# A change to a kernel

A Trainium2 kernel in raw Bass. Each change is traced through the code before it is run; then its result is given, and at the end why.

## The inputs

From the reference program:

~~~python
D_MODEL = 1024
BATCH = 1
SEQ = 512
DEPTH = 2
N_HEADS = 16
N_KV_HEADS = 4
HEAD_DIM = 64
GROUP = N_HEADS // N_KV_HEADS
ATTN_WIDTH = N_HEADS * HEAD_DIM
KV_WIDTH = N_KV_HEADS * HEAD_DIM
WINDOW = 128
BLOCK = 128
ATTN_IN = 2 * ATTN_WIDTH + 2 * KV_WIDTH
POOL_WIDTH = D_MODEL
POOL_WINDOWS = (2, 4, 8, 16)
N_POOL_GROUPS = len(POOL_WINDOWS)
POOL_GC = POOL_WIDTH // N_POOL_GROUPS
POOL_IN = 2 * POOL_WIDTH
N_MIXERS = 2
N_A = (DEPTH + 1) // 2
N_B = DEPTH // 2
EPS = 1e-6
CHUNK = 64
Q_BLOCK = 128
ROPE_THETA = 10000.0
SB_HEAD_DIM = 64
SB_WIDTH = D_MODEL // 2
SB_HEADS = SB_WIDTH // SB_HEAD_DIM
DF_HEAD_DIM = 64
DF_WIDTH = D_MODEL - SB_WIDTH
DF_HEADS = DF_WIDTH // (2 * DF_HEAD_DIM)
MIX_WIDTH = SB_WIDTH + DF_WIDTH
PROJ_WIDTH = 3 * SB_WIDTH + 3 * DF_WIDTH
D_FF = 4 * D_MODEL
_drawn_inputs = setup_inputs
def setup_inputs(seed=0):
    out = dict(first_inputs(seed))
    for name, value in second_inputs(seed + 1).items():
        if name != "x":
            out[name + "_2"] = value
    return out
def setup_inputs(seed=0):
    import zlib
    import numpy as np
    out = dict(_drawn_inputs(seed))
    spreads = {}
    factors = {'attn_sinks': 8.0,
     'attn_norm_2': 4.056,
     'subln_norm_2': 7.766,
     'lam_q2_2': 8.0,
     'mlp_norm_2': 3.682,
     'final_norm_2': 2.845}
    for name, (base, spread) in spreads.items():
        noise = np.random.default_rng([zlib.crc32(name.encode()), seed]).standard_normal(out[name].shape)
        drawn = base * np.exp(spread * noise) if base else spread * noise
        out[name] = __import__('jax').numpy.asarray(drawn.astype(out[name].dtype))
    for name, factor in factors.items():
        out[name] = (out[name] * factor).astype(out[name].dtype)
    return out
~~~

## The kernel

This version passes the check below. Parts that the changes do not touch are left out, as marked.

~~~python
import math
from contextlib import ExitStack
import concourse.bass as bass
from concourse import mybir
F32 = mybir.dt.float32
F32R = mybir.dt.float32r
BF16 = mybir.dt.bfloat16
ALU = mybir.AluOpType
ACT = mybir.ActivationFunctionType
P = 128
EPS = 1e-6
NEG = -1e30
class Tally:
    def __init__(self):
        self.n = {}
    def take(self, name, k=1):
        before = self.n.get(name, 0)
        self.n[name] = before + k
        return before
def make_plan(depth):
    tally = Tally()
    def slot(kind, j, results, **more):
        return dict(kind=kind, j=j, t=tally.take("t"), r=tally.take("r", results), n=results, steps=[], **more)
# ... lines 24 to 96 left out
def build(nc, x, norm_g, attn_w_in, attn_sinks, attn_w_out, pool_w_in, pool_w_mix, pool_scale,
          pool_w_out, final_g, w_in_2, w_o_2, attn_norm_2, subln_norm_2, lam_q1_2, lam_k1_2,
          lam_q2_2, lam_k2_2, mlp_norm_2, w_ff1_2, w_ff2_2, final_norm_2, rope_table, out):
    S, D = x.shape[1], x.shape[2]
    KT = D // P
    NB = S // P
    DEPTH = w_in_2.shape[0]
    FF = w_ff1_2.shape[2]
    BLOCKS = FF // D
    plan = make_plan(DEPTH)
    LAST_T = plan["tiles"]
    NS = S + NB
    POOL_W = (2, 4, 8, 16)
    PAD = max(POOL_W)
    ZOFF = {3: 0, 2: 512, 0: 896, 1: 1024}
    CHUNKS = [(0, 512, [3]), (512, 512, [2, 0]), (1024, 256, [1])]
    G_NORM, G_FINAL, G_SCALE, G_ATTN, G_MLP, G_LAST, G_SUB = 0, 16, 24, 32, 48, 64, 72
    GROWS = G_SUB + DEPTH
    G_MID = GROWS
    with ExitStack() as ctx:
        def sb(name, shape, dt=F32, c=ctx):
            return c.enter_context(nc.sbuf_tensor(name, shape, dt))
        def sem(name):
            return ctx.enter_context(nc.semaphore(name))
        xT = sb("xT", [P, KT, S])
        XH, XL = sb("XH", [P, KT, S], F32R), sb("XL", [P, KT, S], F32R)
        MH, ML = sb("MH", [P, KT, S], F32R), sb("ML", [P, KT, S], F32R)
        operands = {"X": (XH, XL), "M": (MH, ML)}
        raw = sb("raw", [P, 2, KT * 256])
        WH, WL = sb("WH", [P, 4, KT * P], F32R), sb("WL", [P, 4, KT * P], F32R)
# ... lines 127 to 144 left out
        rstd, res_rstd, nt = sb("rstd", [P, NS]), sb("res_rstd", [P, NS]), sb("nt", [P, NS])
# ... lines 146 to 148 left out
        U = ctx.enter_context(nc.psum_tensor("U", [P, 2, 512], F32))
        Z = ctx.enter_context(nc.psum_tensor("Z", [P, 1536], F32))
        PP = ctx.enter_context(nc.psum_tensor("PP", [P, 2, 512], F32))
        O = ctx.enter_context(nc.psum_tensor("O", [P, 512], F32))
# ... lines 153 to 156 left out
        kd = sb("kd", [P, 4, S], c=a0)
# ... lines 158 to 168 left out
        keys, queries, values = (sb(n, [P, 4, S], c=a2) for n in ("keys", "queries", "values"))
        qk = {"dfk": keys, "dfq": queries, "dfv": values, "sbk": keys, "sbq": queries, "sbv": values}
        cs = sb("cs", [P, 2, S], c=a2)
# ... lines 172 to 182 left out
        cs_landed, rope_shifted, rope_done = sem("cs_landed"), sem("rope_shifted"), sem("rope_done")
        psum_done, result_taken = sem("psum_done"), sem("result_taken")
# ... lines 185 to 217 left out
        NORMS = 3 + 2 * DEPTH
        MID = 2
# ... lines 220 to 222 left out
        def raw_view(t):
            k = 4 if t in wo_tiles else 8
            n = 4 * 256 // k
            return raw[:, t // 2 % 2, :].rearrange("p (k n) -> p k n", k=k)[:, :, n * (t % 2):n * (t % 2) + n], k
        def w_slot(w, t, k):
            return w[:, t % 4, :].rearrange("p (k n) -> p k n", k=k)
        def x_bank(kt):
            return [U[:, 0, :], U[:, 1, :], PP[:, 0, :], PP[:, 1, :], O[:], Z[:, 512:1024], Z[:, 1024:1536], U[:, 1, :]][kt]
        def y_bank(m):
            return [PP[:, 0, :], PP[:, 1, :], O[:], Z[:, 0:512], Z[:, 1024:1536], U[:, 0, :], U[:, 1, :], PP[:, 0, :]][m]
        def rev(ap, z0, z1):
            return ap[:, z0:z1][:, ::-1]
        def rows(w, c0, n=256):
            return w[:, c0:c0 + n].rearrange("(k p) n -> p k n", p=P)
# ... lines 237 to 268 left out
        def _(sp):
            for s in range(NB):
                sp.dma_start(xin[:, s, :], x[0, s * P:(s + 1) * P, :]).then_inc(in_landed, 16)
                if s:
                    dst, src = gains[3 + s]
                    sp.dma_start(dst, src).then_inc(gains_landed, 16)
            pairs, layers = pair_sources()
            def load(p, src, phase, parity):
                if phase is not None:
                    sp.wait_ge(lo_done, phase)
                k = src.shape[1]
                dst = raw[:, parity, :].rearrange("p (k n) -> p k n", k=k)
                sp.dma_start(dst, src).then_inc(raw_landed[parity], 16)
            p = 0
            for src in pairs[:2]:
# ... lines 284 to 307 left out
        def _(pool):
# ... lines 309 to 332 left out
            for s in range(NORMS):
# ... lines 334 to 355 left out
                if s in (2, 4):
                    before = [w for w in plan["pool"] if w["kind"] == "out"][0]["r"] if s == 2 else plan["ff", 0][1]
                    pool.wait_ge(result_taken, before)
                    pool.dma_start(cs[:], rope_table).then_inc(cs_landed, 16)
                if s:
                    pool.wait_ge(z_done, all_stats[s - 1 if s <= MID else s]["zd"] + 1)
                for i in range(sums[s]):
# ... lines 363 to 365 left out
                    if i < ahead:
                        g.tensor_scalar(dst[:], sq[:, n % 2, :], EPS * D / P if dst is acc else 0.0, None, ALU.add).then_inc(acc_done, 1)
                    else:
                        pool.wait_ge(acc_done, n + 1 - ahead)
                        g.tensor_tensor(dst[:], dst[:], sq[:, n % 2, :], ALU.add).then_inc(acc_done, 1)
                    n += 1
        @block.scalar
        def _(act):
            a = nc.scalar
            loop_r = [0]
            count = dict(step=0, hi=0, xh=0, sq=0, xt=0, negm=0, mh=0, stat=0, sbl=0, sbd=0, od=0, gate=0)
            def after(ins):
                count["step"] += 1
                ins.then_inc(act_step, 1)
                act.wait_ge(act_step, count["step"])
            def conv(t, loop=None):
                if loop is None:
                    if t >= LAST_T:
                        return
                    act.wait_ge(raw_landed[t // 2 % 2], 16 * (t // 4 + 1))
                    if t >= 4:
                        act.wait_ge(psum_done, freed[t - 4])
                else:
                    act.wait_ge(raw_landed[t // 2 % 2], loop * 64 + 16 * (t // 4 + 1))
                    act.wait_ge(psum_done, loop * 16 + (loop_r[0] + t - 3))
                src, shape = raw_view(t)
                a.activation(w_slot(WH, t, shape), src, ACT.Copy).then_inc(hi_done, 1)
            def prep(row, kt, r, first=False, dst=XH, mid=False):
                act.wait_ge(result_taken, r + 1)
                if row is not None:
                    if first:
                        act.wait_ge(gain_ready, 1)
                    a.activation(dst[:, kt, :], xT[:, kt, :], ACT.Copy, scale=gain[:, row + kt:row + kt + 1]).then_inc(xh_ready, 1)
                for i in range(2 if mid else 1):
                    n = count["sq"]
                    if n >= 2:
                        act.wait_ge(acc_done, n - 1)
                    kw = dict(scale=gain[:, G_FINAL + kt:G_FINAL + kt + 1]) if i else {}
                    a.activation(sq[:, n % 2, :], xT[:, kt, :], ACT.Square, **kw).then_inc(sq_ready, 1)
                    count["sq"] += 1
            def stat(st, c0=0):
                act.wait_ge(z_done, st["zd"] + 1)
                y = (res_rstd if st.get("res") else rstd)[:, c0:]
                after(a.activation(y, Z[:, c0:NS], ACT.Ln))
                a.activation(y, y, ACT.Exp, scale=-0.5).then_inc(stat_y, 1)
            def mh(src, j, dst=None, **kw):
                a.activation((dst or MH)[:, j, :], src, ACT.Copy, **kw).then_inc(mh_ready, 1)
                count["mh"] += 1
            def sigmoid(s):
                act.wait_ge(result_taken, s["r"] + 1)
                e = sq[:, s["j"] % 2, :]
                after(a.activation(e, tb[:, s["j"] % 2, :], ACT.Exp, scale=-1.0))
                after(a.activation(e, e, ACT.Ln, bias=1.0))
                a.activation(e, e, ACT.Exp, scale=-1.0).then_inc(gate_e, 1)
            def swa_exp(h):
                act.wait_ge(negm_ready, count["negm"] + 1)
                count["negm"] += 1
                sl = pr[:, h % 3, :]
                for n in range(NB):
                    lo_, hi_ = (0, P) if n == 0 else (256 * n - P, 256 * n + P)
                    a.activation(sl[:, lo_:hi_], sl[:, lo_:hi_], ACT.Exp, bias=small[:, 8 * (h % 2) + n:8 * (h % 2) + n + 1],
                                 accum_out=small[:, 16 + 8 * (h % 2) + n:17 + 8 * (h % 2) + n])
                a.activation(small[:, 20 + 8 * (h % 2):24 + 8 * (h % 2)], small[:, 8 * (h % 2):8 * (h % 2) + 4], ACT.Exp,
                             bias=sink[:, h:h + 1]).then_inc(exp_done, 1)
            def swa_steps(s, half):
                for st in s["steps"]:
                    if st.get("half") != half or st["op"] != "swa_t":
                        continue
                    act.wait_ge(p0_done, st["p0"] + 1)
                    a.activation(pt0[:, 0:512], PP[:, 0, :], ACT.Copy).then_inc(p0_free, 1)
                for st in s["steps"]:
                    if st.get("half") == half and st["op"] == "swa_qk":
                        swa_exp(st["h"])
                for st in s["steps"]:
                    if st.get("half") == half and st["op"] == "swa_t" and st["h"] % 2:
                        act.wait_ge(o_done, st["o"] + 1)
                        a.activation(oraw[:, st["h"] // 2, :], O[:], ACT.Copy).then_inc(o_free, 1)
            def df_out(st, l):
                act.wait_ge(p0_done, st["p0"] + 1)
                mh(PP[:, 0, :], 4 + st["h"], XH, scale=gain[:, G_SUB + l:G_SUB + l + 1])
            def t_first(st):
                act.wait_ge(p0_done, st["p0"] + 1)
                a.activation(pt[:, :, 384:512], PP[:, 0, :].rearrange("p (k q) -> p k q", q=P), ACT.Copy).then_inc(p0_free, 1)
            def layer_begin(s, l):
                late = any(st["op"] == "sb_qk" for st in s["steps"])
                if late:
                    conv(s["t"] + 2)
                for st in s["steps"]:
                    if st["op"] == "sb_o":
                        act.wait_ge(o_done, st["o"] + 1)
                        mh(O[:], st["h"] // 2, XH)
                    if st["op"] == "df_f":
                        d = st["h"]
                        act.wait_ge(o_done, [y["o"] for x in plan["layer", l] for y in x["steps"] if y["op"] == "t" and y["df"] and y["h"] == d][0] + 1)
                        act.wait_ge(dfw_ready, 3 * (4 * l + d + 1))
                        for n in range(NB):
                            i = a.activation(sq[:, 1, n * P:(n + 1) * P], O[:, n * P:(n + 1) * P], ACT.Square,
                                             scale=small[:, 24 + n:25 + n], accum_out=small[:, 40 + n:41 + n])
                        i.then_inc(ss_ready, 1)
                        act.wait_ge(sub_v, 4 * l + d + 1)
                        after(a.activation(small[:, 52:56], small[:, 44:48], ACT.Ln))
                        a.activation(small[:, 52:56], small[:, 52:56], ACT.Exp, scale=-0.5).then_inc(sub_y, 1)
                if not late and not s.get("second"):
                    conv(s["t"] + 2)
                for st in s["steps"]:
                    if st["op"] == "sb_qk":
                        for c, (c0, cn, _) in enumerate(CHUNKS):
                            act.wait_ge(z_done, st["zd"] + c + 1)
                            e = ea[:, 0, c0:c0 + cn]
                            after(a.activation(e, Z[:, c0:c0 + cn], ACT.Abs))
                            after(a.activation(e, e, ACT.Exp, scale=-1.0))
                            a.activation(e, e, ACT.Ln, bias=1.0).then_inc(sbl_ready, 1)
                    if st["op"] == "df_qk":
                        for other in s["steps"]:
                            if other["op"] == "t":
                                t_first(other)
                            if other["op"] == "df_f":
                                df_out(other, l)
                        act.wait_ge(negm_ready, count["negm"] + 1)
                        count["negm"] += 1
                        m = st["m"]
                        for n in range(NB):
                            r = ea[:, m, ZOFF[n]:ZOFF[n] + P * (n + 1)]
                            i = a.activation(r, r, ACT.Exp, bias=small[:, 4 * m + n:4 * m + n + 1],
                                             accum_out=small[:, 16 + 4 * m + n:17 + 4 * m + n])
                        i.then_inc(exp_done, 1)
            def layer_end(s, l):
                for st in s["steps"]:
                    if st["op"] == "df_f" and not any(x["op"] == "df_qk" for x in s["steps"]):
                        df_out(st, l)
                    if st["op"] == "t" and not any(x["op"] == "df_qk" for x in s["steps"]):
                        t_first(st)
                for st in s["steps"]:
                    if st["op"] == "sb_qk":
                        for c, (c0, cn, _) in enumerate(CHUNKS):
                            act.wait_ge(sbd_ready, count["sbd"] + 1)
                            count["sbd"] += 1
                            a.activation(ea[:, 1 + st["h"] % 2, c0:c0 + cn], ea[:, 1 + st["h"] % 2, c0:c0 + cn], ACT.Exp).then_inc(w_ready, 1)
                for st in s["steps"]:
                    if st["op"] == "t" and not st["df"]:
                        act.wait_ge(p0_done, st["p0"] + 2)
                        a.activation(pt[:, 0:2, 128:256], PP[:, 0, 0:256].rearrange("p (k q) -> p k q", q=P), ACT.Copy).then_inc(p0_free, 1)
            act.preload_act_table_set("natural_log_exp_and_others")
            for dst, src in gains[:4]:
                act.dma_start(dst, src).then_inc(gains_landed, 16)
            for dst, src in common:
                act.dma_start(dst, src).then_inc(par_landed, 16)
            for kt in range(KT):
                prep(G_NORM, kt, kt, True)
                if kt in (1, 4):
                    conv(kt // 4)
            act.wait_ge(lam_dot, 2 * DEPTH)
            a.activation(lame[:], lamd[:], ACT.Exp).then_inc(lam_exp, 1)
            for s in plan["attn"]:
                t, j = s["t"], s["j"]
                kind = s["kind"]
                conv(t + 2)
                for st in s["steps"]:
                    if st["op"] == "stat":
                        stat(st)
                for half in range(2):
                    swa_steps(s, half)
                if kind == "z":
                    if j:
# ... lines 530 to 537 left out
            for s in plan["pool"]:
                t, j, kind = s["t"], s["j"], s["kind"]
                if kind != "mix":
                    conv(t + 2)
                for st in s["steps"]:
                    stat(st)
                if kind == "pu" and j or kind == "pz" and j == 0:
                    i = j - 1 if j else 7
                    act.wait_ge(gate_o, 8 + i + 1)
                    mh(pf[:, i % 2, :], i)
                if kind == "pz" and j < 7:
                    sigmoid(s)
                if kind == "mix":
                    if j == 0:
                        sigmoid(plan["pool"][15])
                    for i in range(4):
                        act.wait_ge(result_taken, s["r"] + i + 1)
                        mh(tb[:, i % 2, :], 2 * i + j, XH)
                        if i == 1:
                            conv(t + 2)
                if kind == "out":
                    prep(G_MID, j, s["r"], dst=MH, mid=True)
            for l in range(DEPTH):
                for s in plan["layer", l]:
                    t, j = s["t"], s["j"]
                    layer_begin(s, l)
                    for st in s["steps"]:
                        if st["op"] == "stat":
                            stat(st)
                    layer_end(s, l)
                    if s["kind"] in ("dfk", "dfq"):
                        act.wait_ge(psum_done, s["r"] + 1)
                        act.wait_ge(result_taken, s["r"])
                        for q in range(4):
                            o = q ^ 1
                            i = a.activation(tb[32 * q:32 * q + 32, 0, :], U[32 * o:32 * o + 32, s["r"] % 2, :], ACT.Copy)
                        i.then_inc(rope_shifted, 1)
                    if s["kind"] == "wo" and s["second"]:
                        for i in range(2):
                            prep(G_MLP + 8 * l, 2 * (j - 4) + i, s["r"] + i, dst=MH)
                            if i == 0:
                                conv(t + 2)
                t0, r0 = plan["ff", l]
                loop_r[0] = r0 - t0
                m0 = count["mh"]
                def ff_block(b, first=False, last=False):
                    for i in range(16):
                        if t0 + 16 * (BLOCKS - 1) + i + 2 < LAST_T or not last:
                            conv(t0 + i + 2, b)
                        if first and i == 0:
                            stat(plan["ff_stat", l])
                        if i < 8:
                            act.wait_ge(result_taken, b * 16 + (r0 + i + 1))
                            a.activation(sq[:, i % 2, :], tb[:, i % 2, :], ACT.Square).then_inc(u_sq, 1)
                            a.activation(XH[:, i, :], tb[:, i % 2, :], ACT.Square).then_inc(mh_ready, 1)
                        elif last:
                            prep(G_ATTN + 8 * (l + 1) if l < DEPTH - 1 else None, i - 8, r0 + 16 * b + i, dst=MH)
                ff_block(0, first=True)
                with act.Fori(1, BLOCKS - 1) as b:
                    ff_block(b)
# ... lines 598 to 601 left out
            for m in range(1, 2 * NB, 2):
                n, c = m % NB, 512 * (m // NB)
                act.wait_ge(y_done, m + 1)
                a.activation(yrow[:, n, c:c + 512], y_bank(m), ACT.Copy, scale=rstd[:, S + n:S + n + 1]).then_inc(y_act, 1)
        @block.vector
        def _(dve):
            v = nc.vector
            loop_r = [0]
            count = dict(step=0, xh=0, xg=0, exp=0, gate_e=0, mh=0, stat=0, sbl=0, usq=0, ss=0)
            def after(ins):
                count["step"] += 1
                ins.then_inc(dve_step, 1)
                dve.wait_ge(dve_step, count["step"])
            def conv(t, loop=None):
                if loop is None:
                    if t >= LAST_T:
                        return
                    dve.wait_ge(raw_landed[t // 2 % 2], 16 * (t // 4 + 1))
                    dve.wait_ge(hi_done, t + 1)
                    if t >= 4:
                        dve.wait_ge(psum_done, freed[t - 4])
                else:
                    dve.wait_ge(raw_landed[t // 2 % 2], loop * 64 + 16 * (t // 4 + 1))
                    dve.wait_ge(hi_done, loop * 16 + (t + 1))
                    dve.wait_ge(psum_done, loop * 16 + (loop_r[0] + t - 3))
                src, shape = raw_view(t)
                v.tensor_tensor(w_slot(WL, t, shape), src, w_slot(WH, t, shape).bitcast(F32), ALU.subtract).then_inc(lo_done, 1)
            def prep_lo(row, kt, to=(XH, XL)):
                count["xh"] += 1
                dve.wait_ge(xh_ready, count["xh"])
                v.scalar_tensor_tensor(out=to[1][:, kt, :], in0=xT[:, kt, :], scalar=gain[:, row + kt:row + kt + 1],
                                       in1=to[0][:, kt, :].bitcast(F32), op0=ALU.mult, op1=ALU.subtract).then_inc(xg_ready, 1)
            def stat(st, c0=0):
                count["stat"] += 1
                dve.wait_ge(z_done, st["zd"] + 1)
                dve.wait_ge(stat_y, count["stat"])
                y, t = (res_rstd if st.get("res") else rstd)[:, c0:], nt[:, c0:]
                after(v.scalar_tensor_tensor(out=t, in0=y, scalar=-0.5, in1=y, op0=ALU.mult, op1=ALU.mult))
                v.tensor_tensor(t, t, Z[:, c0:NS], ALU.mult).then_inc(z_free, 1)
                dve.wait_ge(z_free, st["z"] + 1)
                i = v.scalar_tensor_tensor(out=y, in0=t, scalar=1.5, in1=y, op0=ALU.add, op1=ALU.mult)
                if c0 == 0 and not st.get("res"):
                    after(i)
                else:
                    i.then_inc(rstd_done, 1)
            def result(r, loop=None, per=16):
                if loop is None:
                    dve.wait_ge(psum_done, r + 1)
                    if r:
                        dve.wait_ge(result_taken, r)
                else:
                    dve.wait_ge(psum_done, loop * per + (r + 1))
                    dve.wait_ge(result_taken, loop * per + r)
                return U[:, r % 2, :]
            def low(full, j, dst=None, hi=None):
                count["mh"] += 1
                dve.wait_ge(mh_ready, count["mh"])
                v.tensor_tensor((dst or ML)[:, j, :], full, (hi or MH)[:, j, :].bitcast(F32), ALU.subtract).then_inc(m_ready, 1)
            def swa_softmax_a(st):
                h = st["h"]
# ... lines 662 to 674 left out
            def swa_softmax_b(h):
                b = 8 * (h % 2)
                dve.wait_ge(exp_done, h + 1)
                after(v.tensor_tensor(small[:, 16 + b:20 + b], small[:, 16 + b:20 + b], small[:, 20 + b:24 + b], ALU.add))
                after(v.reciprocal(small[:, 36 + b:40 + b], small[:, 16 + b:20 + b]))
                for n in range(NB):
                    lo_, hi_ = (0, P) if n == 0 else (256 * n - P, 256 * n + P)
                    r = pr[:, h % 3, lo_:hi_]
                    i = v.tensor_scalar(r, r, small[:, 36 + b + n:37 + b + n], None, ALU.mult)
                i.then_inc(p_ready, 1)
            def swa_steps(s, half):
                for st in s["steps"]:
                    if st.get("half") == half and st["op"] == "swa_qk":
                        swa_softmax_a(st)
                for st in s["steps"]:
                    if st.get("half") == half and st["op"] == "swa_t":
                        dve.wait_ge(p1_done, st["p1"] + 1)
                        v.tensor_copy(pt0[:, 512:896], PP[:, 1, 0:384]).then_inc(p1_free, 1)
                        if st["h"] + 1 < 16:
                            swa_softmax_b(st["h"] + 1)
                    elif st.get("half") == half and st["op"] == "swa_qk" and st["h"] == 1:
                        swa_softmax_b(0)
            def t_rest(st):
                dve.wait_ge(p1_done, st["p1"] + 1)
                v.tensor_copy(pt[:, 0:3, 256:384], PP[:, 1, 0:384].rearrange("p (k q) -> p k q", q=P))
                v.tensor_copy(pt[:, 0, 0:128], PP[:, 1, 384:512]).then_inc(p1_free, 1)
                if st["df"]:
                    dve.wait_ge(p0_done, st["p0"] + 2)
                    v.tensor_copy(pt[:, 0:2, 128:256], PP[:, 0, 0:256].rearrange("p (k q) -> p k q", q=P)).then_inc(p0_free, 1)
            def layer_begin(s, l):
                for st in s["steps"]:
                    if st["op"] == "sb_o":
                        count["mh"] += 1
                        dve.wait_ge(mh_ready, count["mh"])
                        j = st["h"] // 2
                        v.tensor_tensor(XL[:, j, :], O[:], XH[:, j, :].bitcast(F32), ALU.subtract).then_inc(m_ready, 1)
                        dve.wait_ge(m_ready, count["mh"])
                        dve.sem_inc(o_free, 1)
                    if st["op"] == "df_f":
                        count["ss"] += 1
                        dve.wait_ge(ss_ready, count["ss"])
                        lam_init = 0.8 - 0.6 * math.exp(-0.3 * l)
                        after(v.tensor_scalar(small[:, 44:48], small[:, 40:44], 1.0 / P, EPS, ALU.mult, ALU.add))
                        v.tensor_copy(small[:, 48:52], small[:, 44:48]).then_inc(sub_v, 1)
                        dve.wait_ge(sub_v, count["ss"])
                        dve.wait_ge(sub_y, count["ss"])
                        after(v.tensor_tensor(small[:, 56:60], small[:, 52:56], small[:, 52:56], ALU.mult))
                        after(v.tensor_tensor(small[:, 56:60], small[:, 56:60], small[:, 44:48], ALU.mult))
                        after(v.tensor_scalar(small[:, 56:60], small[:, 56:60], -0.5, 1.5, ALU.mult, ALU.add))
                        after(v.tensor_tensor(small[:, 56:60], small[:, 56:60], small[:, 52:56], ALU.mult))
                        after(v.scalar_tensor_tensor(out=small[:, 56:60], in0=small[:, 56:60], scalar=1.0 - lam_init,
                                                     in1=small[:, 24:28], op0=ALU.mult, op1=ALU.mult))
                        for n in range(NB):
                            i = v.tensor_scalar(tb[:, 1, n * P:(n + 1) * P], O[:, n * P:(n + 1) * P], small[:, 56 + n:57 + n], None, ALU.mult)
                        i.then_inc(od_ready, 1)
                        dve.wait_ge(od_ready, count["ss"])
                        dve.sem_inc(o_free, 1)
                for st in s["steps"]:
                    if st["op"] == "df_qk":
                        m = st["m"]
                        dve.wait_ge(z_done, st["zd"] + 1)
                        if 4 * l + st["h"]:
                            dve.wait_ge(dfw_ready, 3 * (4 * l + st["h"]))
                        for n in range(NB):
                            w = P * (n + 1)
                            i = v.tensor_tensor_reduce(ea[:, m, ZOFF[n]:ZOFF[n] + w], Z[:, ZOFF[n]:ZOFF[n] + w], mask_df[:, 512 - w:512],
                                                       1.0, -3.0e38, ALU.add, ALU.max, small[:, 32 + 4 * m + n:33 + 4 * m + n])
                        i.then_inc(z_free, 1)
                        dve.wait_ge(z_free, st["z"] + 1)
                        v.tensor_scalar(small[:, 4 * m:4 * m + 4], small[:, 32 + 4 * m:36 + 4 * m], -1.0, None, ALU.mult).then_inc(negm_ready, 1)
                    if st["op"] == "sb_qk":
                        if st["h"] == 0:
                            dve.wait_ge(dfw_ready, 3 * (4 * l + 4))
                        for c, (c0, cn, blocks) in enumerate(CHUNKS):
                            count["sbl"] += 1
                            dve.wait_ge(sbl_ready, count["sbl"])
                            e, z = ea[:, 0, c0:c0 + cn], Z[:, c0:c0 + cn]
                            after(v.scalar_tensor_tensor(out=e, in0=z, scalar=0.0, in1=e, op0=ALU.max, op1=ALU.add))
                            for n in blocks:
                                z0, z1 = ZOFF[n], ZOFF[n] + P * (n + 1)
                                i = v.tensor_tensor_scan(rev(cc, z0, z1), ones[:].to_broadcast([P, z1 - z0]), rev(ea[:, 0, :], z0, z1), 0.0, ALU.mult, ALU.add)
                            after(i)
                            v.tensor_tensor(ea[:, 1 + st["h"] % 2, c0:c0 + cn], z, cc[:, c0:c0 + cn], ALU.subtract).then_inc(sbd_ready, 1)
                        dve.wait_ge(sbd_ready, count["sbl"])
                        dve.sem_inc(z_free, 1)
# ... lines 760 to 774 left out
            def layer_end(s, l):
                for st in s["steps"]:
                    if st["op"] == "df_f":
                        count["mh"] += 1
                        dve.wait_ge(mh_ready, count["mh"])
                        j = 4 + st["h"]
                        v.scalar_tensor_tensor(out=XL[:, j, :], in0=PP[:, 0, :], scalar=gain[:, G_SUB + l:G_SUB + l + 1],
                                               in1=XH[:, j, :].bitcast(F32), op0=ALU.mult, op1=ALU.subtract).then_inc(m_ready, 1)
                        dve.wait_ge(m_ready, count["mh"])
                        dve.sem_inc(p0_free, 1)
                combine(s, l)
                for st in s["steps"]:
                    if st["op"] == "t" and any(x["op"] == "sb_qk" for x in s["steps"]):
                        t_rest(st)
# ... lines 789 to 792 left out
            for kt in range(KT):
# ... lines 794 to 797 left out
                if kt in (3, 6):
                    conv(kt // 6)
            dve.wait_ge(result_taken, KT)
            prep_lo(G_NORM, KT - 1)
            dve.wait_ge(par_landed, 16 * len(common))
            for l in range(DEPTH):
                for i in range(2):
                    c = slice(64 * l, 64 * l + 64)
                    v.tensor_tensor_reduce(lamw[:], lamv[:, 2 * i, c], lamv[:, 2 * i + 1, c], 1.0, 0.0, ALU.mult, ALU.add,
                                           lamd[:, 2 * l + i:2 * l + i + 1]).then_inc(lam_dot, 1)
# ... lines 808 to 814 left out
            def add_x(ps, kt, last, r):
                i = v.tensor_tensor(xT[:, kt, :], xT[:, kt, :], ps, ALU.add)
                i.then_inc(result_taken, 1)
                if last:
                    dve.wait_ge(result_taken, r + 1)
            def gated(i):
                dve.wait_ge(gate_e, i + 1)
                dve.wait_ge(zo_ready, i + 1)
                v.tensor_tensor(oraw[:, i, :], sq[:, i % 2, :], oraw[:, i, :], ALU.mult).then_inc(gate_o, 1)
            def silu_scale(i):
                dve.wait_ge(gate_e, 8 + i + 1)
                after(v.scalar_tensor_tensor(out=sz[:, i, :], in0=tb[:, i % 2, :], scalar=gain[:, G_SCALE + i:G_SCALE + i + 1],
                                             in1=sq[:, i % 2, :], op0=ALU.mult, op1=ALU.mult))
            for s in plan["attn"]:
                t, j, kind, r = s["t"], s["j"], s["kind"], s["r"]
                def tiles_before():
                    if j:
                        gated(j - 1)
                    if j >= 2:
                        low(oraw[:, j - 2, :], j - 2)
                if kind == "z" and not s["steps"]:
                    tiles_before()
                conv(t + 2)
                for st in s["steps"]:
                    if st["op"] == "stat":
                        stat(st)
                for half in range(2):
                    swa_steps(s, half)
                if kind == "z" and s["steps"]:
                    tiles_before()
                ps = result(r)
                rb = rstd[:, 0:S]
                if kind == "k":
                    for g in range(2):
                        src = slice(64 * g, 64 * g + 64)
                        for half in range(2):
                            i = v.tensor_tensor(kd[64 * half:64 * half + 64, 2 * j + g, :], U[src, r % 2, :], rstd[64 * half:64 * half + 64, 0:S], ALU.mult)
                    i.then_inc(result_taken, 1)
                elif kind == "v":
                    for i in range(2):
                        ps = result(r + i)
                        n = 2 * j + i
                        v.tensor_scalar(v0[:, n, :], ps[:, 0:256], rstd[:, S + n:S + n + 1], None, ALU.mult).then_inc(result_taken, 1)
                elif kind == "q":
                    v.scalar_tensor_tensor(out=q0[:, j % 4, :], in0=ps, scalar=0.125, in1=rb, op0=ALU.mult, op1=ALU.mult).then_inc(result_taken, 1)
                elif kind == "z":
                    v.tensor_tensor(tb[:, j % 2, :], ps, rb, ALU.mult).then_inc(result_taken, 1)
                    if j == 7:
                        low(oraw[:, 6, :], 6)
                        gated(7)
                        dve.wait_ge(gate_o, 8)
                        low(oraw[:, 7, :], 7)
                elif kind == "out":
                    add_x(ps, j, True, r)
                    prep_lo(G_NORM + 8, j)
            def pooled(j):
                w = POOL_W[j // 2]
# ... lines 872 to 875 left out
                while sh < w:
                    dst = 5 if src == 4 else 4
                    after(v.tensor_tensor(pad[:, dst, PAD:], pad[:, src, PAD:], pad[:, src, PAD - sh:PAD + S - sh], ALU.add))
                    src, sh = dst, 2 * sh
                head = pad[:, src, PAD:PAD + w]
                after(v.scalar_tensor_tensor(out=head, in0=head, scalar=float(w), in1=inv_n[:, 0:w], op0=ALU.mult, op1=ALU.mult))
                if j >= 2:
                    dve.wait_ge(m_ready, 8 + j - 1)
                v.scalar_tensor_tensor(out=pf[:, j % 2, :], in0=pad[:, src, PAD:], scalar=1.0 / w, in1=u,
                                       op0=ALU.mult, op1=ALU.subtract).then_inc(gate_o, 1)
            after(v.memset(pad[:, :, 0:PAD], 0.0))
            for s in plan["pool"]:
                t, j, kind, r = s["t"], s["j"], s["kind"], s["r"]
# ... lines 889 to 895 left out
                if kind != "mix":
                    conv(t + 2)
                for st in s["steps"]:
                    stat(st)
                ps = result(r)
                rb = rstd[:, 0:S]
                if kind == "pu":
                    v.tensor_tensor(pad[:, j % 2, PAD:], ps, rb, ALU.mult).then_inc(result_taken, 1)
                elif kind == "pz":
                    v.tensor_tensor(tb[:, j % 2, :], ps, rb, ALU.mult).then_inc(result_taken, 1)
                elif kind == "mix":
                    for i in range(4):
# ... lines 908 to 916 left out
                        if i == 1:
                            conv(t + 2)
                    dve.wait_ge(result_taken, r + 4)
                    low(tb[:, 1, :], 6 + j, XL, XH)
                elif kind == "out":
                    add_x(ps, j, True, r)
                    prep_lo(G_MID, j, (MH, ML))
            rope = [0]
            for l in range(DEPTH):
                for s in plan["layer", l]:
                    t, j, kind, r = s["t"], s["j"], s["kind"], s["r"]
                    first = any(st["op"] == "sb_qk" for st in s["steps"])
                    if first:
                        conv(t + 2)
                    layer_begin(s, l)
                    if not first:
                        for st in s["steps"]:
                            if st["op"] == "t":
                                t_rest(st)
                        if not s.get("second"):
                            conv(t + 2)
                    for st in s["steps"]:
                        if st["op"] == "stat" and not st.get("res"):
                            stat(st)
                            dve.wait_ge(cs_landed, 16 * (l + 1))
                            for i in range(2):
                                after(v.tensor_tensor(cs[:, i, :], cs[:, i, :], rstd[:, 0:S], ALU.mult))
                    layer_end(s, l)
                    ps = result(r)
                    rb = rstd[:, 0:S]
                    if kind in ("dfk", "dfq"):
                        rope[0] += 1
                        dve.wait_ge(rope_shifted, rope[0])
                        scale = 0.125 if kind == "dfq" else 1.0
                        v.scalar_tensor_tensor(out=qk[kind][:, j, :], in0=ps, scalar=scale, in1=cs[:, 0, :], op0=ALU.mult, op1=ALU.mult)
                        after(v.scalar_tensor_tensor(out=tb[:, 0, :], in0=tb[:, 0, :], scalar=scale, in1=cs[:, 1, :], op0=ALU.mult, op1=ALU.mult))
                        v.tensor_tensor(qk[kind][:, j, :], tb[:, 0, :], qk[kind][:, j, :], ALU.add).then_inc(result_taken, 1)
                    elif kind == "sbk":
                        v.tensor_tensor(qk[kind][:, j, :], ps, rb, ALU.mult).then_inc(result_taken, 1)
                    elif kind == "sbq":
                        v.scalar_tensor_tensor(out=qk[kind][:, j, :], in0=ps, scalar=0.125, in1=rb, op0=ALU.mult, op1=ALU.mult).then_inc(result_taken, 1)
                    elif kind in ("dfv", "sbv"):
                        for i in range(2):
                            if i:
                                ps = result(r + i)
                            n = 2 * (j % 2) + i
                            c = 256 * (j // 2)
                            v.tensor_scalar(qk[kind][:, n, c:c + 256], ps[:, 0:256], rstd[:, S + n:S + n + 1], None, ALU.mult).then_inc(result_taken, 1)
                    elif kind == "wo":
                        if l == 0 and j == 0:
                            dve.wait_ge(xt_ready, KT)
                        for i in range(2):
                            if i:
                                ps = result(r + i)
                            kt = 2 * (j % 4) + i
                            add_x(ps, kt, s["second"], r + i)
                            if s["second"] and i == 0:
                                conv(t + 2)
                            if s["second"]:
                                prep_lo(G_MLP + 8 * l, kt, (MH, ML))
                    for st in s["steps"]:
                        if st.get("res"):
                            stat(st)
                t0, r0 = plan["ff", l]
                loop_r[0] = r0 - t0
                m0 = count["mh"]
                u0 = count["usq"]
                def ff_block(b, first=False, last=False):
                    for i in range(16):
                        if t0 + 16 * (BLOCKS - 1) + i + 2 < LAST_T or not last:
                            conv(t0 + i + 2, b)
                        if first and i == 0:
                            stat(plan["ff_stat", l])
                        ps = result(r0 + i, b)
                        if i < 8:
                            v.scalar_tensor_tensor(out=tb[:, i % 2, :], in0=ps, scalar=0.0, in1=rstd[:, 0:S], op0=ALU.max,
                                                   op1=ALU.mult).then_inc(result_taken, 1)
                            dve.wait_ge(u_sq, b * 8 + (u0 + i + 1))
                            dve.wait_ge(mh_ready, b * 8 + (m0 + i + 1))
                            v.tensor_tensor(XL[:, i, :], sq[:, i % 2, :], XH[:, i, :].bitcast(F32), ALU.subtract).then_inc(m_ready, 1)
                        else:
                            kt = i - 8
# ... lines 999 to 1011 left out
            for m in range(0, 2 * NB, 2):
                n, c = m % NB, 512 * (m // NB)
                dve.wait_ge(y_done, m + 1)
                v.tensor_scalar(yrow[:, n, c:c + 512], y_bank(m), rstd[:, S + n:S + n + 1], None, ALU.mult).then_inc(y_dve, 1)
        @block.tensor
        def _(pe):
            mm = nc.tensor.matmul
            xg = [0]
            def begin(r, loop=None):
                if r < KT + 2:
                    need = {KT - 1: 2, KT: 1, KT + 1: KT}.get(r)
                    if need:
                        pe.wait_ge(result_taken, need)
                elif loop is None:
                    if r >= 2:
                        pe.wait_ge(result_taken, r - 1)
                else:
                    pe.wait_ge(result_taken, loop * 16 + (r - 1))
                return U[:, r % 2, :]
            def three(o, wh, wl, xh, xl, first, last, **kw):
                mm(o, wl, xh, start=first, stop=False, **kw)
                mm(o, wh, xl, start=False, stop=False, **kw)
                return mm(o, wh, xh, start=False, stop=last, **kw)
# ... lines 1035 to 1087 left out
            def stat(st):
                if not st.get("res"):
                    pe.wait_ge(acc_done, sum(squares[:stats[0] + 1]))
                    stats[0] += 1
                if st["z"]:
                    pe.wait_ge(z_free, st["z"])
                terms = [(eps_w, acc), (mean_w, acc_mid)] if st.get("mid") else [(mean_w, acc)]
                for i, (w, x) in enumerate(terms):
                    mm(Z[:, 0:S], w[:], x[:], start=i == 0, stop=i == len(terms) - 1)
                for n in range(NB):
                    for i, (w, x) in enumerate(terms):
                        last = mm(Z[:, 512 + n:513 + n], x[:, P * n:P * n + P], w[:, 0:1], start=i == 0, stop=i == len(terms) - 1)
                last.then_inc(z_done, 1)
# ... lines 1101 to 1112 left out
            def swa_qk(st):
                h = st["h"]
                j, g, b = h // 2, h // 4, 64 * (h % 2)
                q = [s for s in plan["attn"] if s["kind"] == "q" and s["j"] == j][0]
                pe.wait_ge(result_taken, q["r"] + 1)
                pe.wait_ge(z_free, st["z"])
                rows_ = slice(b, b + 64)
                for n in range(NB):
                    k0 = max(n - 1, 0) * P
                    o0 = 256 * n + (P if n == 0 else 0)
                    i = mm(Z[:, o0:256 * n + 256], q0[rows_, j % 4, P * n:P * n + P], kd[rows_, g, k0:P * n + P], start=True, stop=True)
                i.then_inc(z_done, 1)
# ... lines 1125 to 1190 left out
            def pair_slot(l, kind, j):
                return [s for s in plan["layer", l] if s["kind"] == kind and s["j"] == j][0]
# ... lines 1193 to 1214 left out
            def t_src(st):
                return cc[:] if st["df"] else ea[:, 1 + st["h"] % 2, :]
# ... lines 1217 to 1229 left out
            def t2(st, l):
                w = t_src(st)
                done, n = (dfw_ready, 3 * (4 * l + st["h"])) if st["df"] else (w_ready, 3 * (8 * l + st["h"]))
                pe.wait_ge(done, n + 3)
                pe.wait_ge(p0_free, st["p0"] + 1)
                for k in range(2):
                    i = nc.tensor.transpose(PP[:, 0, P * k:P * k + P], w[:, 1024 + P * k:1152 + P * k], ident[:])
                i.then_inc(p0_done, 1)
# ... lines 1238 to 1258 left out
            def df_f(st, l):
                pe.wait_ge(od_ready, 4 * l + st["h"] + 1)
                pe.wait_ge(p0_free, st["p0"])
                for n in range(NB):
                    i = nc.tensor.transpose(PP[:, 0, P * n:P * n + P], tb[:, 1, P * n:P * n + P], ident[:])
                i.then_inc(p0_done, 1)
# ... lines 1265 to 1317 left out
            def y_turn(m):
                half, n = m // NB, m % NB
                for k in range(4):
                    pe.wait_ge(xt_ready, KT + 4 * half + k + 1)
                    i = nc.tensor.transpose(y_bank(m)[:, P * k:P * k + P], xf[:, 4 * half + k, P * n:P * n + P], ident[:])
                i.then_inc(y_done, 1)
# ... lines 1324 to 1341 left out
INPUTS = ["x", "norm_g", "attn_w_in", "attn_sinks", "attn_w_out", "pool_w_in", "pool_w_mix", "pool_scale",
          "pool_w_out", "final_g", "w_in_2", "w_o_2", "attn_norm_2", "subln_norm_2", "lam_q1_2", "lam_k1_2",
          "lam_q2_2", "lam_k2_2", "mlp_norm_2", "w_ff1_2", "w_ff2_2", "final_norm_2"]
def kernel(**inputs):
# ... lines 1346 to 1350 left out
    for name in INPUTS:
        a = np.ascontiguousarray(inputs[name])
        arrays["in_" + name] = a
        args.append(nc.dram_tensor("in_" + name, a.shape, mybir.dt.from_np(a.dtype), kind="ExternalInput").ap())
# ... lines 1355 to 1360 left out
    args.append(nc.dram_tensor("in_rope_table", table.shape, mybir.dt.float32, kind="ExternalInput").ap())
    args.append(nc.dram_tensor("out_x", inputs["x"].shape, mybir.dt.float32, kind="ExternalOutput").ap())
# ... lines 1363 to 1365 left out
~~~

## The check

Each version is built for the chip and then run in the instruction-level simulator with its race detector on. The run must end, and the outputs must be finite and agree with the reference within bounds. A version can fail by a data race, a semaphore race, a deadlock, NaN or inf, wrong values, a read of memory that it has not written, or a refusal by the build. The simulator fills memory that was never written with NaN and refuses most reads of bytes that still belong to an earlier tile. The race detector takes semaphore waits and drains, with what follows from them, as order. Queue order serves between TensorE's matmuls and transposes, except in the row-tile case below; on another engine it does not order a compute instruction's write after an earlier compute instruction's read, whatever the distance. It also counts as data races, when nothing orders them, two engines on one PSUM bank and 32-partition quadrant, reads included; two matmuls from different row tiles of one tiling mode into one bank and quadrant; and two Pool instructions in which different Q7 cores both read or both write the same 16 partitions, the cores being counted from each operand's start partition. A wait on an engine's compute instruction covers its earlier compute instructions. Most reads of SBUF or PSUM bytes last written under another tensor's name are refused, padding included.

## Change 1, to the kernel above

~~~diff
--- before.py
+++ after.py
@@ -465,7 +465,7 @@
                         act.wait_ge(sub_v, 4 * l + d + 1)
                         after(a.activation(small[:, 52:56], small[:, 44:48], ACT.Ln))
                         a.activation(small[:, 52:56], small[:, 52:56], ACT.Exp, scale=-0.5).then_inc(sub_y, 1)
-                if not late and not s.get("second"):
+                if not late:
                     conv(s["t"] + 2)
                 for st in s["steps"]:
                     if st["op"] == "sb_qk":
@@ -561,9 +561,6 @@
                 for s in plan["layer", l]:
                     t, j = s["t"], s["j"]
                     layer_begin(s, l)
-                    for st in s["steps"]:
-                        if st["op"] == "stat":
-                            stat(st)
                     layer_end(s, l)
                     if s["kind"] in ("dfk", "dfq"):
                         act.wait_ge(psum_done, s["r"] + 1)
@@ -572,11 +569,12 @@
                             o = q ^ 1
                             i = a.activation(tb[32 * q:32 * q + 32, 0, :], U[32 * o:32 * o + 32, s["r"] % 2, :], ACT.Copy)
                         i.then_inc(rope_shifted, 1)
+                    for st in s["steps"]:
+                        if st["op"] == "stat":
+                            stat(st)
                     if s["kind"] == "wo" and s["second"]:
                         for i in range(2):
                             prep(G_MLP + 8 * l, 2 * (j - 4) + i, s["r"] + i, dst=MH)
-                            if i == 0:
-                                conv(t + 2)
                 t0, r0 = plan["ff", l]
                 loop_r[0] = r0 - t0
                 m0 = count["mh"]
@@ -835,9 +833,6 @@
                 if kind == "z" and not s["steps"]:
                     tiles_before()
                 conv(t + 2)
-                for st in s["steps"]:
-                    if st["op"] == "stat":
-                        stat(st)
                 for half in range(2):
                     swa_steps(s, half)
                 if kind == "z" and s["steps"]:
@@ -848,8 +843,18 @@
                     for g in range(2):
                         src = slice(64 * g, 64 * g + 64)
                         for half in range(2):
-                            i = v.tensor_tensor(kd[64 * half:64 * half + 64, 2 * j + g, :], U[src, r % 2, :], rstd[64 * half:64 * half + 64, 0:S], ALU.mult)
+                            dst = slice(64 * half, 64 * half + 64)
+                            if j:
+                                i = v.tensor_tensor(kd[dst, 2 * j + g, :], U[src, r % 2, :], rstd[dst, 0:S], ALU.mult)
+                            else:
+                                i = v.tensor_copy(kd[dst, 2 * j + g, :], U[src, r % 2, :])
                     i.then_inc(result_taken, 1)
+                    if j == 0:
+                        for st in s["steps"]:
+                            stat(st)
+                        dve.wait_ge(result_taken, r + 1)
+                        for g in range(2):
+                            v.tensor_tensor(kd[:, g, :], kd[:, g, :], rb, ALU.mult)
                 elif kind == "v":
                     for i in range(2):
                         ps = result(r + i)
@@ -935,20 +940,16 @@
                                 t_rest(st)
                         if not s.get("second"):
                             conv(t + 2)
-                    for st in s["steps"]:
-                        if st["op"] == "stat" and not st.get("res"):
-                            stat(st)
-                            dve.wait_ge(cs_landed, 16 * (l + 1))
-                            for i in range(2):
-                                after(v.tensor_tensor(cs[:, i, :], cs[:, i, :], rstd[:, 0:S], ALU.mult))
+                    if kind == "dfk" and j == 0:
+                        dve.wait_ge(cs_landed, 16 * (l + 1))
                     layer_end(s, l)
                     ps = result(r)
                     rb = rstd[:, 0:S]
                     if kind in ("dfk", "dfq"):
                         rope[0] += 1
-                        dve.wait_ge(rope_shifted, rope[0])
                         scale = 0.125 if kind == "dfq" else 1.0
                         v.scalar_tensor_tensor(out=qk[kind][:, j, :], in0=ps, scalar=scale, in1=cs[:, 0, :], op0=ALU.mult, op1=ALU.mult)
+                        dve.wait_ge(rope_shifted, rope[0])
                         after(v.scalar_tensor_tensor(out=tb[:, 0, :], in0=tb[:, 0, :], scalar=scale, in1=cs[:, 1, :], op0=ALU.mult, op1=ALU.mult))
                         v.tensor_tensor(qk[kind][:, j, :], tb[:, 0, :], qk[kind][:, j, :], ALU.add).then_inc(result_taken, 1)
                     elif kind == "sbk":
@@ -975,8 +976,12 @@
                             if s["second"]:
                                 prep_lo(G_MLP + 8 * l, kt, (MH, ML))
                     for st in s["steps"]:
-                        if st.get("res"):
+                        if st["op"] == "stat":
                             stat(st)
+                            if not st.get("res"):
+                                v.tensor_tensor(keys[:, 0, :], keys[:, 0, :], rstd[:, 0:S], ALU.mult)
+                                for i in range(2):
+                                    after(v.tensor_tensor(cs[:, i, :], cs[:, i, :], rstd[:, 0:S], ALU.mult))
                 t0, r0 = plan["ff", l]
                 loop_r[0] = r0 - t0
                 m0 = count["mh"]
~~~

### Trace

1. Hunks, in diff order.
 - Scalar `layer_begin`: `conv(t+2)` now also runs for second `wo` slots (WH, `hi_done`).
 - Scalar layer loop: `stat` goes from before `layer_end` to after the rope shift (Z, rstd, `stat_y`).
 - Scalar second `wo`: the inner `conv` is removed.
 - Vector attn: `stat` is removed ahead of `swa_steps`.
 - Vector attn `k`: j = 0 copies raw U into kd, increments `result_taken`, runs `stat`, then scales kd[:, 0:2] by rstd.
 - Vector layer: the early `stat` and cs scaling are removed, leaving the `cs_landed` wait at dfk j = 0.
 - Vector rope: `wait_ge(rope_shifted, rope[0])` moves below the first product, which reads U and cs and writes qk.
 - Vector slot end: every `stat` runs there; a non-res one is followed by scaling of keys[:, 0] and cs.

2. Scalar conv. For a second `wo` slot at tile t, the call waits `raw_landed` for tile t+2 and `psum_done >= freed[t-2]`. Does either depend on work that the scalar engine does later in slot t? The raw half needed by tile t+2 was last held by tiles two pairs earlier, whose `lo_done` comes from vector convs in earlier slots. Tile t-2 belongs to an earlier slot. `hi_done` still rises once per tile in ascending t, so the vector wait `hi_done >= t+3` for tile t+2 matches. The removed inner call balances the added one. No cycle shows in the printed lines; the `freed` table is left out.

3. Attention k, j = 0. The `need` table in `begin` gives r = KT = 8. `result(8)` waits `psum_done >= 9` and `result_taken >= 8`, and reads bank U[:, 0]. Four copies go to kd slots 0 and 1, two partition halves each: PSUM fp32 to SBUF fp32 is legal for the vector engine. The fourth increments `result_taken` to 9.

4. Is kd complete before it is scaled? `dve.wait_ge(result_taken, r + 1)` waits on the fourth copy and covers the three before it. `stat` closes the non-res case with `after(i)`, so rstd is finished too. The scaling has no increment of its own. Its reader is `swa_qk`, which waits `result_taken >= q["r"] + 1`; that increment is on a later vector instruction than the scaling, hence covers it. The values agree, since rstd multiplies each column once. That slot k0 carries the only attention `stat` rests on `make_plan`, left out.

5. Can the later `stat` starve someone? The tensor engine's `stat` needs `acc_done` and, where st["z"] is nonzero, `z_free`. The vector engine now gives `result_taken` 9 before waiting on `z_done`, so it releases the tensor engine sooner. The scalar `stat` needs only `z_done`. No loop appears.

6. Layer stat and cs. At dfk j = 0 the product uses unscaled cs after `cs_landed >= 16*(l+1)`. The final add writes keys[:, 0] and increments `result_taken`. Then `stat` runs with its `after` waits, covering that add and the cs reads; keys[:, 0] and both cs planes are then multiplied by rstd. The rotation keeps columns apart, so scaling afterwards gives the same value. Later q slots increment on the same engine after the keys scaling. The cs reload for layer 1 waits `result_taken >= plan["ff", 0][1]`, beyond every rope slot of layer 0. The data order closes here, with the slot placement again resting on the plan.

7. Stat on the scalar queue. The shift waits `psum_done >= r+1` and `result_taken >= r`, neither of which comes from this slot's vector `stat`. The vector engine waits `rope_shifted` first and `stat_y` afterwards, the same order in which the scalar engine now produces them. With the old scalar order the early wait could have been served too; no deadlock.

8. Rope product. The scalar engine runs `act.wait_ge(psum_done, s["r"] + 1)`, `act.wait_ge(result_taken, s["r"])`, then four copies from `U[32 * o:32 * o + 32, s["r"] % 2, :]`, which cover all four quadrants of bank r%2. The vector engine enters through `result(r)`: `psum_done >= r+1` and `result_taken >= r`. Its first product then has `in0=ps`, that is U[:, r%2, :] on all 128 partitions.

9. Is something left between those reads? Before the change, `dve.wait_ge(rope_shifted, rope[0])` stood ahead of the product, and the increment is on the fourth scalar copy, so the scalar reads ended first. Now that wait stands after the product. Nothing makes the scalar engine wait for the product either: its `result_taken >= r` is the previous result. For the first rope slot, with `rope[0]` = 1, both engines are released by the same two values. For a middle slot such as dfk j = 1, `layer_end` may delay one side but adds no edge between these reads. The last dfq slot has the same form.

10. Does a pair of reads matter? The Trainium skill's page "PSUM — Partial Sum Buffer" states that any two engines on one bank and quadrant collide, a ScalarE read against a VectorE read included, with an error raised and readers mostly getting wrong data. The check counts reads too. The suspicion stands for every dfk and dfq slot in both layers.

11. tb beside it. The in-place product on tb[:, 0] still follows the `rope_shifted` wait, so it reads complete shifted data. The intermediate in `qk[kind]` is covered by `after` before the add reads it. Only the U bank is exposed.

12. Weighing. The attention rework, the conv move and the late scaling close on `result_taken`, `dve_step` and `stat_y`. The unordered scalar and vector reads of U bank r%2 do not close, and are first met at dfk j = 0 of layer 0. No edge exists on any schedule, so the detector is expected to report a PSUM bank conflict there, before any comparison of outputs.

Verdict before the run: it fails with a data race (chance of passing: 4 in 100).

### Result

The version failed with a data race.

~~~text
PsumBankConflict: PSUM bank conflict (core 0): DVE READ(U) and the earlier Activation READ(U) both use PSUM bank 0, partitions 32-63, and nothing orders them: the earlier instruction is Activation instruction #304 and engine DVE is only synchronized with Activation instructions through #303.
Prior Instruction I-1245 : ACT Activation wait:S[result_taken]>=70 out=[dt.float32@tb_set:[[1024, 32], [1, 512]]] in=[dt.float32@U_set+32768:[[1024, 32], [1, 512]], 0, 1, 0] func=ActivationFunctionType.Copy 
Current Instruction I-3907 : DVE TensorScalarPtr wait:S[result_taken]>=70 out=[dt.float32@keys_set:[[2048, 128], [1, 512]]] in=[dt.float32@U_set:[[1024, 128], [1, 512]], 1, dt.float32@cs_set:[[1024, 128], [1, 512]]] op0=AluOpType.mult reverse0=False op1=AluOpType.mult reverse1=False apply_transpose=False is_tensor_scalar_addr=False is_scalar_tensor_tensor=True is_tensor_tensor_scan=False negate_second_output=False 
~~~

## Trying a fix

Steps 8 to 10 found this: Activation I-1245 (#304) copies from U, DVE I-3907 reads the same PSUM bank 0, both waiting only `result_taken` >= 70; DVE knows Activation through #303. The moved `rope_shifted` wait must precede the product again, since both reads need the same bank.

~~~diff
--- before.py
+++ after.py
@@ -949,6 +949,6 @@
                         rope[0] += 1
                         scale = 0.125 if kind == "dfq" else 1.0
+                        dve.wait_ge(rope_shifted, rope[0])
                         v.scalar_tensor_tensor(out=qk[kind][:, j, :], in0=ps, scalar=scale, in1=cs[:, 0, :], op0=ALU.mult, op1=ALU.mult)
-                        dve.wait_ge(rope_shifted, rope[0])
                         after(v.scalar_tensor_tensor(out=tb[:, 0, :], in0=tb[:, 0, :], scalar=scale, in1=cs[:, 1, :], op0=ALU.mult, op1=ALU.mult))
                         v.tensor_tensor(qk[kind][:, j, :], tb[:, 0, :], qk[kind][:, j, :], ALU.add).then_inc(result_taken, 1)
~~~

The fourth scalar copy raises `rope_shifted`, so the wait covers all four reads of U before the vector product starts, in every dfk and dfq slot. No cycle arises: the shift needs only `psum_done` and `result_taken` of earlier work, and precedes the late scalar `stat`. The late scaling of kd, keys and cs stays. What remains is a second fault in code after this point, such as the moved conv or the left-out plan; that risk looks small. Chance of passing: 88 in 100.

The patched version passed the check.

The pass confirms the cure: the scalar reads now end before the vector product starts; the patched version was not run on a chip. It takes back the moved `rope_shifted` wait, and keeps the rest. "Waiting only `result_taken`" is false: `act.wait_ge(psum_done, s["r"] + 1)` and `result(r)` also wait `psum_done`. "Must precede" is too strong: a scalar wait for the product would also order the reads.

## Why change 1 failed

Two engines' reads of one PSUM bank and quadrant need an order, even though neither changes data: the check counts them, and the Trainium skill's page "PSUM — Partial Sum Buffer" gives `PSUM_COLLISION` and mostly wrong data for such reads. Before the change, the `rope_shifted` wait ahead of the product did two jobs: it announced the shifted data and kept the bank apart. A chip would be harmed where the reads overlap (not run).

The trace in hindsight. The forecast was right. Steps 8 to 10 decided it and hold: same release values, the wait moved after the product, reads counted. Step 3 is wrong that the `need` table gives r = 8: the table only lists values of r, and the slot's r comes from the left-out `make_plan`. With r = KT = 1024/128 = 8, the waits that step 3 names are right. Step 12 puts the conv move on `result_taken`, `dve_step` and `stat_y`; by the code of `conv` it rests on `raw_landed`, `psum_done` and `hi_done`. Steps 2, 3, 4 and 6 rested in part on left-out lines (`freed`, slot placement in `make_plan`). The patched version keeps the moved `stat` calls, the raw kd copy with later scaling, the late keys and cs scaling, and the moved scalar `conv`; its pass settles those doubts for the check, not for a chip.

To carry over. When a semaphore wait is moved below an instruction, list every operand that instruction reads or writes, and ask whether the wait also kept another engine's access to the same PSUM bank and quadrant apart, reads included, not only whether its data was ready.
